# A change to a kernel

A Trainium2 kernel in Tile. Each change is traced through the code before it is run; then its result is given, and at the end why.

## The inputs

From the reference program:

~~~python
D_MODEL = 1024
BATCH = 1
SEQ = 1024
DEPTH = 2
GRID_W = 64
CTX_LEN = 256
HEAD_DIM = 64
ROPE_THETA = 10000.0
EPS = 1e-6
ATTN_SCALE = HEAD_DIM ** -0.5
Q_BLOCK = 128
ATT_WIDTH = D_MODEL // 2
ATT_HEADS = ATT_WIDTH // HEAD_DIM
ATT_KV_HEADS = ATT_HEADS // 4
ATT_GROUP = ATT_HEADS // ATT_KV_HEADS
ATT_KV_WIDTH = ATT_KV_HEADS * HEAD_DIM
POOL_WINDOWS = (2, 4, 8, 16)
POOL_WIDTH = D_MODEL // 4
POOL_GROUP_DIM = POOL_WIDTH // len(POOL_WINDOWS)
NA_WIDTH = D_MODEL // 4
NA_HEADS = NA_WIDTH // HEAD_DIM
NA_KH_MAX = 8
NA_KW = 16
MIX_WIDTH = ATT_WIDTH + POOL_WIDTH + NA_WIDTH
IN_SPLITS = (ATT_WIDTH, ATT_KV_WIDTH, ATT_KV_WIDTH, ATT_WIDTH,
             POOL_WIDTH, POOL_WIDTH,
             NA_WIDTH, NA_WIDTH, NA_WIDTH, NA_WIDTH)
IN_OFFSETS = tuple(int(o) for o in np.cumsum((0,) + IN_SPLITS))
IN_WIDTH = IN_OFFSETS[-1]
SPLIT_POINTS = IN_OFFSETS[1:-1]
kernel_name = "hybrid_parallel_heads_diffusion_block"
_drawn_inputs = setup_inputs
def setup_inputs(seed: int = 0) -> dict:
    key = jax.random.key(seed)
    ks = jax.random.split(key, 16)
    f32 = jnp.float32
    n = lambda k, shape: jax.random.normal(k, shape, f32)
    return {
        "x": n(ks[0], (BATCH, SEQ, D_MODEL)),
        "c": n(ks[1], (BATCH, D_MODEL)),
        "ctx": n(ks[2], (BATCH, CTX_LEN, D_MODEL)),
        "c_ctx": n(ks[3], (D_MODEL,)),
        "norm_gain": 1.0 + 0.02 * n(ks[4], (DEPTH, D_MODEL)),
        "w_mod": 0.5 * D_MODEL ** -0.5 * n(ks[5], (DEPTH, D_MODEL, 3 * D_MODEL)),
        "b_mod": 0.02 * n(ks[6], (DEPTH, 3 * D_MODEL)),
        "w_in": D_MODEL ** -0.5 * n(ks[7], (DEPTH, D_MODEL, IN_WIDTH)),
        "att_q_gain": 1.0 + 0.02 * n(ks[8], (DEPTH, HEAD_DIM)),
        "att_k_gain": 1.0 + 0.02 * n(ks[9], (DEPTH, HEAD_DIM)),
        "pool_w": POOL_GROUP_DIM ** -0.5 * n(ks[10], (DEPTH, len(POOL_WINDOWS), POOL_GROUP_DIM, POOL_GROUP_DIM)),
        "pool_scale": 1.0 + 0.02 * n(ks[11], (DEPTH, POOL_WIDTH)),
        "na_q_gain": 1.0 + 0.02 * n(ks[12], (DEPTH, HEAD_DIM)),
        "na_k_gain": 1.0 + 0.02 * n(ks[13], (DEPTH, HEAD_DIM)),
        "na_rpb": 0.1 * n(ks[14], (DEPTH, NA_HEADS, 2 * NA_KH_MAX - 1, 2 * NA_KW - 1)),
        "w_out": MIX_WIDTH ** -0.5 * n(ks[15], (DEPTH, MIX_WIDTH, D_MODEL)),
    }
def setup_inputs(seed=0):
    import zlib
    import numpy as np
    out = dict(_drawn_inputs(seed))
    spreads = {}
    factors = {'ctx': 5.203,
     'norm_gain': 8.0,
     'b_mod': 4.77,
     'att_q_gain': 8.0,
     'att_k_gain': 8.0,
     'pool_scale': 8.0,
     'na_q_gain': 8.0,
     'na_k_gain': 8.0,
     'na_rpb': 28.187}
    for name, (base, spread) in spreads.items():
        noise = np.random.default_rng([zlib.crc32(name.encode()), seed]).standard_normal(out[name].shape)
        drawn = base * np.exp(spread * noise) if base else spread * noise
        out[name] = __import__('jax').numpy.asarray(drawn.astype(out[name].dtype))
    for name, factor in factors.items():
        out[name] = (out[name] * factor).astype(out[name].dtype)
    return out
~~~

## The kernel

This version passes the check below. Parts that the changes do not touch are left out, as marked.

~~~python
from contextlib import ExitStack
import concourse.bass as bass
import concourse.tile as tile
from concourse import mybir
from concourse._compat import with_exitstack
F32 = mybir.dt.float32
F32R = mybir.dt.float32r
BF16 = mybir.dt.bfloat16
AF = mybir.ActivationFunctionType
ALU = mybir.AluOpType
AX = mybir.AxisListType
PSUM = bass.MemoryType.PSUM
DRAM = bass.MemoryType.DRAM
P = 128
D = 1024
SEQ = 1024
CTX = 256
NT = SEQ + CTX
DEPTH = 2
KT = D // P
NTL = SEQ // P
NTT = NT // P
HD = 64
EPS = 1e-6
NEG = -1e30
PB = 7
QB = 7
GA_SHIFTS = [[(), (0, 1), (2, 3), ()], [(4, 5), (6, 7), (8, 9), ()], [(10, 11), (12, 13), (14, 15), ()], [(16, 17), (18, 19), (), ()], [(), (), (), ()]]
C_AQ, C_AK, C_AG, C_BZ, C_NQ, C_NV, C_NG = 0, 512, 768, 1280, 1792, 2304, 2560
POOL_W = (2, 4, 8, 16)
RPB_PAD = 64
RPB_H = 15 * 31
RPB_S = 2 * RPB_PAD + DEPTH * 4 * RPB_H
def na_keys(j):
    if j < 2:
        return 0, 4, 6 - 2 * j
    if j < 6:
        return j - 2, 5, None
    return 4, 4, 14 - 2 * j
# ... lines 40 to 42 left out
    def __init__(self):
        self.q = []
    def later(self, k, fn):
        self.q.append((k, fn))
    def tick(self):
        due = [fn for k, fn in self.q if k <= 0]
        self.q = [(k - 1, fn) for k, fn in self.q if k > 0]
        for fn in due:
            fn()
    def flush(self):
        while self.q:
            self.tick()
# ... lines 55 to 62 left out
):
    nc = tc.nc
    PE, ACT, DVE, POOL, SP = nc.tensor, nc.scalar, nc.vector, nc.gpsimd, nc.sync
    def pool(name, bufs=1, space=None, side=None):
        kw = {}
        if space is not None:
            kw["space"] = space
        if space is not DRAM:
            kw["reuse_waits"] = "tile"
        if side is not None:
            kw["side"] = side
        return tc.tile_pool(name=name, bufs=bufs, **kw)
# ... lines 75 to 80 left out
    ps_b = [pss.tile([P, 512], F32, name=f"ps_b{i}") for i in range(3)]
    ps_c = pss.tile([P, 512], F32, name="ps_c")
# ... lines 83 to 85 left out
    def use_banks(kind):
        wide.px.close()
        wp_ = wide.px.enter_context(pool(f"psw{wide.b}_{wide.n}", 1, PSUM))
        n, w = (4, 512) if kind == "one" else (2, 1024)
        wide.t = [wp_.tile([P, w], F32, name=f"ps_w{i}") for i in range(n)]
    def ps_wide(name):
        wide.n += 1
        return wide.t[wide.n % len(wide.t)]
    ps_pair = ps_bank = ps_wide
    def ps_one(name):
        wide.b += 1
        return ps_b[wide.b % 3]
    def ps_acc(name):
        return ps_c
    def dt_(shape, name, dt=F32):
        return dram.tile(shape, dt, name=name)
# ... lines 102 to 112 left out
    ident = const.tile([P, P], F32, name="ident")
    SP.dma_start(out=ident, in_=k_ident)
    ones = const.tile([P, 64], F32, name="ones")
    DVE.memset(ones, 1.0)
    onec = const.tile([P, 1], F32, name="onec")
    DVE.memset(onec, 1.0)
    cmask = const.tile([P, 64], F32, name="cmask")
    SP.dma_start(out=cmask, in_=k_mask)
    edge = const.tile([P, 2, 16], F32, name="edge")
    gcol = const.tile([P, 4, DEPTH], F32, name="gcol")
    def load_gains():
        for i, g in enumerate((na_k_gain, att_k_gain, att_q_gain, na_q_gain)):
            for hf in range(2):
                SP.dma_start(out=gcol[hf * 64:(hf + 1) * 64, i, :], in_=g.rearrange("l d -> d l"))
        DVE.tensor_scalar(out=gcol[:, 2:4], in0=gcol[:, 2:4], scalar1=0.125, scalar2=None, op0=ALU.mult)
    hh = const.tile([P, KT, NT], F32R, name="hh")
    hl = const.tile([P, KT, NT], F32R, name="hl")
    cvec = const.tile([P, KT, 2], F32, name="cvec")
    acol = const.tile([P, DEPTH, 2, KT], F32, name="acol")
    bcol = const.tile([P, DEPTH, 2, KT], F32, name="bcol")
    nbcol = const.tile([P, DEPTH, 2, KT], F32, name="nbcol")
    def rsqrt(v, n, tag):
        t = small.tile([P, n], F32, tag=tag + "t", name="rs_t")
        y = small.tile([P, n], F32, tag=tag + "y", name="rs_y")
        a = small.tile([P, n], F32, tag=tag + "a", name="rs_a")
        ACT.activation(out=t, in_=v, func=AF.Ln)
        ACT.activation(out=y, in_=t, func=AF.Exp, scale=-0.5)
        DVE.tensor_tensor(out=a, in0=y, in1=y, op=ALU.mult)
        DVE.scalar_tensor_tensor(out=a, in0=a, scalar=-0.5, in1=v, op0=ALU.mult, op1=ALU.mult)
        DVE.scalar_tensor_tensor(out=y, in0=a, scalar=1.5, in1=y, op0=ALU.add, op1=ALU.mult)
        return y
    def sigmoid(dst, src):
        ACT.activation(out=dst, in_=src, func=AF.Exp, scale=-1.0)
        ACT.activation(out=dst, in_=dst, func=AF.Ln, bias=onec)
        ACT.activation(out=dst, in_=dst, func=AF.Exp, scale=-1.0)
    def mod_part(l, c0, wpool, wbufs):
        st = _Env()
        def step(k):
            if k == 0:
                st.b = wpool.tile([P, 256], F32, name="bmod")
# ... lines 153 to 156 left out
            t = wpool.tile([P, D], F32, name="wmod", bufs=wbufs)
# ... lines 158 to 161 left out
            if k == KT - 1:
                m = wpool.tile([P, 256], F32, name="msb")
                for n in range(4):
                    r = slice(32 * n, 32 * n + 2)
                    DVE.tensor_tensor(out=m[r], in0=st.ps[r, 0:256], in1=st.b[r], op=ALU.add)
                    SP.dma_start(out=modd[l][:, c0 + n * 256:c0 + (n + 1) * 256], in_=m[r])
        return [lambda k=k: step(k) for k in range(KT)]
    def mod_cols(l):
        g = small.tile([P, KT], F32, tag="gcol", name="gcol")
        SP.dma_start(out=g, in_=norm_gain[l].rearrange("(k p) -> p k", p=P))
        for v in range(2):
            SP.dma_start(out=bcol[:, l, v, :], in_=modd[l][v, 0:D].rearrange("(k p) -> p k", p=P))
            s = small.tile([P, KT], F32, tag="scol", name="scol")
            SP.dma_start(out=s, in_=modd[l][v, D:2 * D].rearrange("(k p) -> p k", p=P))
            DVE.scalar_tensor_tensor(out=acol[:, l, v, :], in0=s, scalar=1.0, in1=g, op0=ALU.add, op1=ALU.mult)
            DVE.tensor_scalar(out=nbcol[:, l, v, :], in0=bcol[:, l, v, :], scalar1=-1.0, scalar2=None, op0=ALU.mult)
    def rows3(t):
        return t.rearrange("p (k c) -> p k c", c=P)
    def h_norm(n, hp=None):
        ss = small.tile([P, 4], F32, tag="lnss", name="lnss")
        xts, outs = [], []
        def add(xt):
            o = rows3(hp.tile([P, D], F32, name="xn", bufs=4)) if hp else hl[:, :, NTL * P:(NTL + 1) * P]
            i = len(xts)
            xts.append(xt)
            outs.append(o if hp else xt)
            ACT.activation(out=o, in_=xt, func=AF.Square, accum_out=ss[:, i:i + 1])
        def done():
            vv = small.tile([P, 4], F32, tag="lnv", name="lnv")
            DVE.tensor_scalar(out=vv[:, :n], in0=ss[:, :n], scalar1=1.0 / D, scalar2=EPS, op0=ALU.mult, op1=ALU.add)
            y = rsqrt(vv[:, :n], n, "ln")
            for i, xt in enumerate(xts):
                DVE.tensor_scalar(out=outs[i], in0=xt, scalar1=y[:, i:i + 1], scalar2=None, op0=ALU.mult)
            return outs
        return add, done
    def h_norm_all(xts):
        add, done = h_norm(len(xts))
        for xt in xts:
            add(xt)
        return done()
    def h_steps(l, t0, xns, hp, tname="htmp"):
# ... lines 203 to 205 left out
        def step(k):
            ps = ps_one("ps_ht")
            for i in range(n):
                PE.transpose(ps[:, i * P:(i + 1) * P], xns[i][:, k, :], ident)
            a, b, nb = acol[:, l, v, k:k + 1], bcol[:, l, v, k:k + 1], nbcol[:, l, v, k:k + 1]
            dst = hh[:, k, t0 * P:t0 * P + w]
            ACT.activation(out=dst, in_=ps[:, :w], func=AF.Identity, scale=a, bias=b)
            tmp = hp.tile([P, 512], F32, name=tname, bufs=2)
            POOL.tensor_scalar(out=tmp[:, :w], in0=dst.bitcast(F32), scalar1=1.0, scalar2=nb, op0=ALU.mult, op1=ALU.add)
            DVE.scalar_tensor_tensor(out=hl[:, k, t0 * P:t0 * P + w], in0=ps[:, :w], scalar=a, in1=tmp[:, :w],
                                     op0=ALU.mult, op1=ALU.subtract)
        return [lambda k=k: step(k) for k in range(KT)]
    def x_rows(t):
        return x[0, t * P:(t + 1) * P, :] if t < NTL else ctx_in[0, (t - NTL) * P:(t - NTL + 1) * P, :]
    def split_w(pair, raw, cols):
        ACT.activation(out=pair[0][:, cols], in_=raw, func=AF.Copy)
        DVE.tensor_tensor(out=pair[1][:, cols], in0=raw, in1=pair[0][:, cols].bitcast(F32), op=ALU.subtract)
    CHUNKS = ((0, 4), (4, 4), (8, 2))
# ... lines 224 to 230 left out
    def load_x(t0, n, tiles):
        for i, xt in enumerate(tiles):
            SP.dma_start(out=xt, in_=rows3(x_rows(t0 + i)))
        return tiles
    x0 = load_x(0, 4, [rows3(pm.tile([P, D], F32, name="xt", bufs=8)) for _ in range(4)])
    vrow = pm.tile([40, P], F32, name="vrow")
# ... lines 237 to 239 left out
    sel = pm.tile([P, 2], F32, name="sel")
    SP.dma_start(out=sel, in_=k_sel)
    def mod_load(j):
        blk = stg.tile([P, KT, 256], F32, name="wmod", bufs=4)
        for i in range(2):
            SP.dma_start(out=blk[:, :, i * P:(i + 1) * P],
                         in_=w_mod[0, :, i * D + j * P:i * D + (j + 1) * P].rearrange("(k p) c -> p k c", p=P))
        return blk
    def mod_rows(blk):
        ps = ps_acc("ps_mod")
        for k in range(KT):
            g = k % 4 * 32
            PE.matmul(ps[g:g + 32, 0:256], csel[:, k, :], blk[:, k, :], start=(k < 4), stop=(k >= 4))
        m = pm.tile([P, 256], F32, name="mrows", bufs=2)
        ACT.activation(out=m, in_=ps[:, 0:256], func=AF.Copy)
        return m
    def mod_set(j, m):
        ps = ps_one("ps_sel")
        for i in range(2):
            PE.matmul(ps[:, 2 * i:2 * i + 2], m[:, i * P:(i + 1) * P], sel, start=True, stop=True)
        DVE.tensor_scalar(out=acol[:, 0, :, j], in0=ps[:, 2:4], scalar1=vcol[:, 32 + j:33 + j], scalar2=vcol[:, 16 + j:17 + j],
                          op0=ALU.add, op1=ALU.mult)
        DVE.tensor_scalar(out=bcol[:, 0, :, j], in0=ps[:, 0:2], scalar1=vcol[:, 24 + j:25 + j], scalar2=None, op0=ALU.add)
        DVE.tensor_scalar(out=nbcol[:, 0, :, j], in0=bcol[:, 0, :, j], scalar1=-1.0, scalar2=None, op0=ALU.mult)
# ... lines 264 to 266 left out
    vcol = pm.tile([P, 40], F32, name="vcol")
    DVE.tensor_copy(vcol, ps[:, 0:40])
    DVE.tensor_scalar(out=vcol[:, 32:40], in0=vcol[:, 32:40], scalar1=1.0, scalar2=None, op0=ALU.add)
    csig = pm.tile([P, 16], F32, name="csig")
# ... lines 271 to 273 left out
    csel = pm.tile([P, KT, 32], F32, name="csel")
# ... lines 275 to 277 left out
    def emit_bias(kz):
        z = kz.tile([64, RPB_PAD], F32, name="rpbz")
        DVE.memset(z, 0.0)
        SP.dma_start(out=rpbd[:, 0:RPB_PAD], in_=z)
        SP.dma_start(out=rpbd[:, RPB_S - RPB_PAD:], in_=z)
        SP.dma_start(out=rpbd[:, RPB_PAD:RPB_S - RPB_PAD],
                     in_=na_rpb.rearrange("l h a b -> (l h a b)").unsqueeze(0).to_broadcast([64, DEPTH * 4 * RPB_H]))
    def head(src, h, kind, cols):
        return src[h // 2, kind, h % 2 * 64:(h % 2 + 1) * 64, cols]
    def load_parts(t, src, h, cols, top=0):
        for kind in range(2):
            i = kind ^ top
            SP.dma_start(out=t[i * 64:(i + 1) * 64].bitcast(F32), in_=head(src, h, kind, cols))
    for l in range(DEPTH):
# ... lines 292 to 302 left out
        def fill(n=1):
            for _ in range(n):
                if todo:
                    todo.pop(0)()
        def load_w_tile(cols, k):
            wh = wp.tile([P, 512], F32R, name="wh", bufs=9)
            wl = wp.tile([P, 512], F32R, name="wl", bufs=9)
            raw = wp.tile([P, 512], F32, name="wraw", bufs=4)
            o = 0
            for c0, w in cols:
                SP.dma_start(out=raw[:, o:o + w], in_=w_in[l, k * P:(k + 1) * P, c0:c0 + w])
                o += w
            split_w((wh, wl), raw[:, :o], slice(0, o))
            return wh, wl
        def load_w(cols):
            return [load_w_tile(cols, k) for k in range(KT)]
        def proj_tok(W, t, n, off=0):
            ps = ps_bank("ps_tok")
            ts_ = slice(t * P, (t + 1) * P)
            for k in range(KT):
                wh, wl = W[k]
                a, b = hh[:, k, ts_], hl[:, k, ts_]
                PE.matmul(ps[:, :n], a, wh[:, off:off + n], start=(k == 0), stop=False)
                PE.matmul(ps[:, :n], a, wl[:, off:off + n], start=False, stop=False)
                PE.matmul(ps[:, :n], b, wh[:, off:off + n], start=False, stop=(k == KT - 1))
            return ps
        def feat_step(ps, W, k, f, t0, n):
            wh, wl = W[k]
            fs, ts_ = slice(f * P, (f + 1) * P), slice(t0, t0 + n)
            PE.matmul(ps[:, :n], wh[:, fs], hh[:, k, ts_], start=(k == 0), stop=False)
            PE.matmul(ps[:, :n], wh[:, fs], hl[:, k, ts_], start=False, stop=False)
            PE.matmul(ps[:, :n], wl[:, fs], hh[:, k, ts_], start=False, stop=(k == KT - 1))
        def proj_feat(W, f, t0, n, bank=None):
            ps = (bank or ps_bank)("ps_feat")
            for k in range(KT):
                feat_step(ps, W, k, f, t0, n)
            return ps
        def silu_to(dst, ps, n, s=None):
            s = s or wp.tile([P, 512], F32, name="sig", bufs=2)
            sigmoid(s[:, :n], ps)
            DVE.tensor_tensor(out=dst, in0=ps, in1=s[:, :n], op=ALU.mult)
        ntok = SEQ if last else NT
        L = ntok + (24 if last else 32)
        streams = [(0, 8, SEQ)] + ([] if last else [(SEQ, 24 + SEQ, CTX)])
        def pool_mix(f):
            z = zt[:, f]
            sa = pb.tile([P, NT + 32], F32, name="sa", tag="sa")
            sb = pb.tile([P, NT + 32], F32, name="sb", tag="sb")
            pl = pb.tile([P, NT], F32, name="pl")
# ... lines 352 to 366 left out
        def pool_out(f, pl):
            wbd = pb.tile([P, P], F32, name="wbd", bufs=2)
# ... lines 369 to 371 left out
            psc = pb.tile([P, 1], F32, name="psc", bufs=2)
# ... lines 373 to 379 left out
        def pool_in(f, t0, n, ps):
            if f < 2:
                o = t0 + (8 if t0 < SEQ else 24)
                ACT.activation(out=zt[:, f, o:o + n], in_=ps[:, :n], func=AF.Copy)
            else:
                silu_to(ub[:, f - 2, t0:t0 + n], ps[:, :n], n)
        if l:
            W = early_w + [load_w_tile([(C_BZ, 512)], k) for k in range(2, KT)]
# ... lines 388 to 403 left out
        else:
            W = []
            banks = [ps_bank("ps_feat") for _ in range(4)]
            rows = None
            x1 = [rows3(pm.tile([P, D], F32, name="xt", bufs=8)) for _ in range(4)]
            for j in range(KT + 4):
# ... lines 410 to 425 left out
                if j == KT:
                    SP.dma_start(out=edge, in_=k_edge)
                    x2 = load_x(NTL, 2, [rows3(pm.tile([P, D], F32, name="xt", bufs=8)) for _ in range(2)])
# ... lines 429 to 439 left out
        if l:
            av = lp.tile([P, NTT, 128], F32, name="av")
        nv = lp.tile([P, NTT, 256], F32, name="nv")
        if not l:
            av = lp.tile([P, NTT, 128], F32, name="av")
# ... lines 445 to 447 left out
        zt = pb.tile([P, 2, NT + 32], F32, name="zt")
        ub = pb.tile([P, 2, NT], F32, name="ub")
# ... lines 450 to 471 left out
        if l == 0:
# ... lines 473 to 475 left out
            for c0 in (0, D, 2 * D):
                todo += mod_part(1, c0, modp, 2)
            todo.append(lambda: mod_cols(1))
        pb = pbx.enter_context(pool(f"pc{l}", side=left))
        if l == 0:
            emit_bias(pb)
        pl = pool_mix(0)
        W = load_w([(C_NG, 256)])
        if l == 0:
            load_gains()
        for t in range(ntq):
            ps = proj_tok(W, t, 256)
            g = wp.tile([P, 512], F32, name="gate", bufs=2)
# ... lines 489 to 496 left out
        W = load_w([(C_AK, 256), (C_NV, 256)])
        ipx = ExitStack()
        def open_ip():
            env.ip = ipx.enter_context(pool(f"ip{l}", side=left))
            ip = env.ip
            cs, sn = [ip.tile([P, NTL, 64], F32, name=n) for n in ("cos", "sin")]
# ... lines 503 to 505 left out
            for nm, gain in (("k", att_k_gain), ("q", att_q_gain)):
                g = ip.tile([P, 64], F32, name="g" + nm)
# ... lines 508 to 510 left out
                ct = ip.tile([P, NTL, 64], F32, name="ct" + nm)
                st = ip.tile([P, NTL, 64], F32, name="st" + nm)
# ... lines 513 to 522 left out
        def qk_norm(ps, nh, t, rope):
            ip = env.ip
            w = nh * 64
            sq = ip.tile([P, 512], F32, name="sq", bufs=2)
            ACT.activation(out=sq[:, :w], in_=ps, func=AF.Square)
            ss = small.tile([P, 8], F32, tag="qss", name="qss")
            DVE.reduce_sum(out=ss[:, :nh], in_=sq[:, :w].rearrange("p (h d) -> p h d", d=64), axis=AX.X)
            v = small.tile([P, 8], F32, tag="qv", name="qv")
            DVE.tensor_scalar(out=v[:, :nh], in0=ss[:, :nh], scalar1=1.0 / HD, scalar2=EPS, op0=ALU.mult, op1=ALU.add)
            y = rsqrt(v[:, :nh], nh, "qk")
            xn = ip.tile([P, 512], F32, name="qkn", bufs=3)
# ... lines 534 to 539 left out
            r = ip.tile([P, 512], F32, name="qkr", bufs=3)
            r2 = ip.tile([P, 512], F32, name="qkr2", bufs=1)
# ... lines 542 to 548 left out
                for hf in range(2):
                    POOL.tensor_tensor(out=rv[:, :, a, hf, :], in0=xv[:, :, a, 1 - hf, :],
                                       in1=sv[:, a, hf, :].unsqueeze(1).to_broadcast([P, nh, 16]), op=ALU.mult)
            POOL.tensor_tensor(out=r[:, :w], in0=r[:, :w], in1=r2[:, :w], op=ALU.add)
            return r
        def qk_store(xr, np_, t, gain, dst):
            ps = ps_one("ps_qk").rearrange("p (a b) -> p a b", a=4)
            for i in range(np_):
                PE.transpose(ps[:, i, :], xr[:, i * P:(i + 1) * P], ident)
            hi = env.ip.tile([P, 4, P], F32R, name="qkhi", bufs=3)
            lo = env.ip.tile([P, 4, P], F32R, name="qklo", bufs=3)
            ts_ = slice(t * P, (t + 1) * P)
            if gain is None:
                ACT.activation(out=hi[:, :np_], in_=ps[:, :np_], func=AF.Copy)
                DVE.tensor_tensor(out=lo[:, :np_], in0=ps[:, :np_], in1=hi[:, :np_].bitcast(F32), op=ALU.subtract)
            else:
                ACT.activation(out=hi[:, :np_], in_=ps[:, :np_], func=AF.Identity, scale=gain)
                DVE.scalar_tensor_tensor(out=lo[:, :np_], in0=ps[:, :np_], scalar=gain, in1=hi[:, :np_].bitcast(F32),
                                         op0=ALU.mult, op1=ALU.subtract)
            for kind, part in enumerate((lo, hi)):
                SP.dma_start(out=dst[:, kind, :, ts_].rearrange("i p t -> p i t"), in_=part[:, :np_].bitcast(F32))
        open_ip()
        for t in list(range(NTL, NTT)) + list(range(NTL)):
            ps = proj_tok(W, t, 512)
            ACT.activation(out=av[:, t, :], in_=ps[:, 128:256], func=AF.Copy)
            ACT.activation(out=nv[:, t, :], in_=ps[:, 256:512], func=AF.Copy)
            lat = t < NTL
            xr = qk_norm(ps[:, 0:128], 2, t, "k" if lat else None)
            fill()
            lag.later(2, lambda xr=xr, t=t, lat=lat: qk_store(xr, 1, t, None if lat else env.gc["ak"], kad))
            lag.tick()
        W = load_w([(C_AQ, 512)])
        for t in range(ntq):
            ps = proj_tok(W, t, 512)
            lat = t < NTL
            xr = qk_norm(ps, 8, t, "q" if lat else None)
            fill()
            lag.later(2, lambda xr=xr, t=t, lat=lat: qk_store(xr, 4, t, None if lat else env.gc["aq"], qad))
            lag.tick()
        W = load_w([(C_NQ, 512)])
        for t in range(NTT):
            if t < ntq:
                ps = proj_tok(W, t, 512)
                xr = qk_norm(ps, 8, t, None)
                lag.later(2, lambda xr=xr, t=t: qk_store(xr, 2, t, env.gc["nq"], qnd))
                lag.later(2, lambda xr=xr, t=t: qk_store(xr[:, 256:512], 2, t, env.gc["nk"], knd))
                fill()
            else:
                ps = proj_tok(W, t, 256, 256)
                xr = qk_norm(ps[:, 0:256], 4, t, None)
                lag.later(2, lambda xr=xr, t=t: qk_store(xr, 2, t, env.gc["nk"], knd))
            lag.tick()
        W = load_w([(C_AG, 512)])
        gates = []
        def gate_tok(t):
            ps = proj_tok(W, t, 512)
            g = wp.tile([P, 512], F32, name="gate", bufs=2)
            silu_to(g, ps, 512)
            SP.dma_start(out=agc[t - NTL], in_=g)
        def gate_out(ps, f, t0, n, s=None):
            g = s or wp.tile([P, 512], F32, name="gate", bufs=2)
            silu_to(g, ps, 512, s)
            SP.dma_start(out=agd[f, :, t0:t0 + n], in_=g)
        def gate_feat(f, t0, n):
            gate_out(proj_feat(W, f, t0, n, ps_one if f == 3 else None), f, t0, n)
        gates = [lambda t=t: gate_tok(t) for t in range(NTL, ntq)]
        gates += [lambda f=f, t0=t0, n=n: gate_feat(f, t0, n) for f in range(4) for t0, n in chunks[:2]]
        for g in gates[:2]:
            g()
            lag.tick()
        lag.flush()
        fill(len(todo))
        pmx.close()
        ipx.close()
        akx, attx = ExitStack(), ExitStack()
        ak_ = akx.enter_context(pool(f"attk{l}", side=left))
        tab_bufs = [(ak_.tile([P, 14, 64], F32, name=f"ntab{i}"), ak_.tile([P, 10, 64], F32, name=f"itab{i}")) for i in range(2)]
        def kst():
            return ak_.tile([P, NT], F32R, name="kst", bufs=6)
        def load_high(src, h):
            k1 = kst()
            for i in range(2):
                SP.dma_start(out=k1[i * 64:(i + 1) * 64].bitcast(F32), in_=head(src, h, 1, slice(0, NT)))
            return k1
        def load_gk(g):
            k1, k2 = load_high(kad, g), kst()
            SP.dma_start(out=k2[64:128].bitcast(F32), in_=head(kad, g, 0, slice(0, NT)))
            POOL.memset(k2[0:64].bitcast(F32), 0.0)
            POOL.memset(k2[0:1].bitcast(F32), 1.0)
            return k1, k2
        def na_table(h):
            T, I = tab_bufs[h % 2]
            for qr in range(2):
                off = RPB_PAD + (l * 4 + h) * RPB_H + (1 - qr) * 31 + 15
                SP.dma_start(out=T[qr * 64:(qr + 1) * 64],
                             in_=bass.AP(rpbd.tensor, rpbd.offset + off, [[RPB_S - 1, 64], [31, 14], [1, 64]]))
            DVE.tensor_tensor(out=T, in0=T, in1=cmask.unsqueeze(1).to_broadcast([P, 14, 64]), op=ALU.add)
        def na_inner(h):
            T, I = tab_bufs[h % 2]
            ACT.activation(out=I, in_=T[:, 2:12], func=AF.Copy)
            POOL.memset(I[0:64, 8:10], NEG)
            POOL.memset(I[64:128, 0:1], NEG)
            POOL.memset(I[64:128, 9:10], NEG)
        def load_nq(h, c0, n):
            t = ak_.tile([P, 512], F32R, name="nq", tag="q", bufs=QB)
            load_parts(t[:, :n], qnd, h, slice(c0, c0 + n), 1 - h % 2)
            return t
        cur = {}
        def na_keys_load(pr):
            heads = (2 * pr, 2 * pr + 1)
            k1 = [load_high(knd, h) for h in heads]
            k2 = kst()
            SP.dma_start(out=k2.bitcast(F32), in_=knd[pr, 0])
            cur["k", pr] = [(k1[hi], k2[hi * 64:(hi + 1) * 64]) for hi in range(2)]
        def na_tables(pr):
            for h in range(2):
                na_table(2 * pr + h)
        def na_inners(pr):
            for h in range(2):
                na_inner(h)
        def na_q(pr, cc):
            cur["q", pr, cc] = [load_nq(2 * pr + hi, cc * 512, 512 if cc < 2 else 256) for hi in range(2)]
        na_keys_load(0)
        na_q(0, 0)
        na_tables(0)
        for g in gates[2:-1]:
            g()
        def store_u(f, t0, n, u, eng=DVE):
            dst = hh[:, f, t0:t0 + n]
            ACT.activation(out=dst, in_=u, func=AF.Copy)
            eng.tensor_tensor(out=hl[:, f, t0:t0 + n], in0=u, in1=dst.bitcast(F32), op=ALU.subtract)
        def pool_u(f, t0, n):
            u = ap_.tile([P, 512], F32, name="fin", tag="fin", bufs=4)
            SP.dma_start(out=u[:, :n], in_=upd[f, :, t0:t0 + n])
            store_u(4 + f, t0, n, u[:, :n])
        def pair_unit(t, f, qs, ks, kbase, vs, k0, nk, tabs, gsrc):
            nl = nk * P
            base = 768 - nl
            nt = nk + 2
            tiles = [k0 + i for i in range(nk)] + [NTL, NTL + 1]
            st = _Env()
            st.s, st.p, st.pt = [None] * 2, [None] * 2, [None] * 2
            def scores(hi):
                q1, q2 = qs(hi)
                k1, k2 = ks[hi]
                S = ps_pair("ps_s")
                segs = [(base, k0 * P, 512 - base), (512, k0 * P + 512 - base, 256)] if nk else []
                segs.append((768, SEQ, 256))
                for o, kc, n in segs:
                    kc -= kbase
                    PE.matmul(S[:, o:o + n], q1, k1[:, kc:kc + n], start=True, stop=False)
                    PE.matmul(S[:, o:o + n], q2, k2[:, kc:kc + n], start=False, stop=True)
                m = small.tile([P, 1], F32, tag="m2", name="m2")
                DVE.reduce_max(out=m, in_=S[:, 768:1024], axis=AX.X)
                if nk:
                    m1 = small.tile([P, 1], F32, tag="m1", name="m1")
                    DVE.tensor_tensor_reduce(out=S[:, base:768], in0=S[:, base:768], in1=tabs[hi], scale=1.0, scalar=m,
                                             op0=ALU.add, op1=ALU.max, accum_out=m1)
                    m = m1
                nm = small.tile([P, 1], F32, tag="nm", name="nm")
                DVE.tensor_scalar(out=nm, in0=m, scalar1=-1.0, scalar2=None, op0=ALU.mult)
                st.s[hi] = S, nm
            def weights(hi):
                if hi == 0:
                    st.gate = ap_.tile([P, P], F32, name="ngate", bufs=3)
                    SP.dma_start(out=st.gate, in_=gsrc)
                    st.rg = ap_.tile([P, P], F32, name="rg", bufs=3)
                S, nm = st.s[hi]
                p = ap_.tile([P, 1024], F32, name="prob", tag="prob", bufs=PB)
                sm = small.tile([P, 1], F32, tag="sm", name="sm")
                ACT.activation(out=p[:, base:1024], in_=S[:, base:1024], func=AF.Exp, bias=nm, accum_out=sm)
                r = small.tile([P, 1], F32, tag="rr", name="rr")
                DVE.reciprocal(out=r, in_=sm)
                POOL.tensor_scalar(out=st.rg[:, hi * 64:(hi + 1) * 64], in0=st.gate[:, hi * 64:(hi + 1) * 64], scalar1=r,
                                   scalar2=0.0, op0=ALU.mult, op1=ALU.add)
                st.p[hi] = p
            def transposes(hi):
                p = st.p[hi]
                blocks = [p[:, base + i * P:base + (i + 1) * P] for i in range(nt)] + ([st.rg] if hi else [])
                pt = ap_.tile([P, 1024], F32, name="probt", tag="prob", bufs=PB)
                for i0 in range(0, len(blocks), 4):
                    part = blocks[i0:i0 + 4]
                    T = ps_one("ps_t")
                    for i, b in enumerate(part):
                        PE.transpose(T[:, i * P:(i + 1) * P], b, ident)
                    o = pt[:, i0 * P:(i0 + len(part)) * P]
                    ACT.activation(out=o, in_=T[:, :len(part) * P], func=AF.Copy)
                st.pt[hi] = pt
            def values():
                o_ps = ps_acc("ps_o")
                for i, kt in enumerate(tiles):
                    for hi in range(2):
                        PE.matmul(o_ps[hi * 64:(hi + 1) * 64, 0:P], vs(hi, kt), st.pt[hi][:, i * P:(i + 1) * P],
                                  start=(i == 0), stop=(i == nt - 1))
                u = ap_.tile([P, P], F32, name="una", bufs=2)
                DVE.tensor_tensor(out=u, in0=o_ps[:, 0:P], in1=st.pt[1][:, nt * P:(nt + 1) * P], op=ALU.mult)
                store_u(f, t * P, P, u, POOL)
            return scores, weights, transposes, values
        units, before = [], {}
        for h in range(2):
            before[2 + h] = [lambda h=h: na_inner(h)]
        def early(i, fn):
            before.setdefault(max(i, 0), []).append(fn)
        order = [0, 1, 6, 7, 4, 5, 2, 3] + list(range(NTL, ntq))
        for pr in range(2):
            s0 = len(units)
            units += [("n", pr, t) for t in order]
            early(s0, lambda pr=pr: na_q(pr, 1))
            if not last:
                early(s0 + 4, lambda pr=pr: na_q(pr, 2))
            if pr == 0:
                early(s0 + 3, lambda: na_keys_load(1))
                for h in range(2):
                    early(s0 + 5 + h, lambda h=h: na_table(2 + h))
                early(len(units) - 1, lambda: na_q(1, 0))
                for h in range(2):
                    early(len(units) + 1 + h, lambda h=h: na_inner(2 + h))
            else:
                early(s0 + 4, lambda: gk(0))
        if not last:
            for g in range(2):
                for pr in range(2):
                    early(len(units) - 2, lambda f=2 * g + pr: ctx_q(f))
                    units += [("c", 2 * g + pr, t) for t in range(NTL, NTT)]
        early(len(units) - 4, lambda: gk(1))
        for i, (f, (t0, n)) in enumerate([(f, c) for f in range(2) for c in chunks]):
            early(2 + 2 * i, lambda f=f, t0=t0, n=n: pool_u(f, t0, n))
        def ctx_q(f):
            cur["cq", f] = []
            for hi in range(2):
                t2 = ap_.tile([P, 2, CTX], F32R, name="cq", tag="fin", bufs=4)
                load_parts(t2[:, 0], qad, 2 * f + hi, slice(SEQ, NT))
                POOL.memset(t2[0:64, 1].bitcast(F32), 0.0)
                SP.dma_start(out=t2[64:128, 1].bitcast(F32), in_=head(qad, 2 * f + hi, 1, slice(SEQ, NT)))
                cur["cq", f].append(t2)
        def make_unit(kind, pr, t):
            if kind == "n":
                cc = t // 4
                qt = cur["q", pr, cc]
                ts_ = slice((t - 4 * cc) * P, (t - 4 * cc + 1) * P)
                if t < NTL:
                    k0, nk, tr = na_keys(t)
                    tabs = [[b.rearrange("p a k -> p (a k)") for b in tb] for tb in tab_bufs]
                    tb = [tabs[hi][1] if tr is None else tabs[hi][0][:, tr * 64:tr * 64 + nk * P] for hi in range(2)]
                else:
                    k0, nk, tb = 0, 0, None
                return pair_unit(t, 6 + pr, lambda hi: (qt[hi][:, ts_], qt[hi][hi * 64:(hi + 1) * 64, ts_]), cur["k", pr], 0,
                                 lambda hi, kt: nv[:, kt, (2 * pr + hi) * 64:(2 * pr + hi + 1) * 64], k0, nk, tb,
                                 ngd[t, :, pr * P:(pr + 1) * P])
            f, g = pr, pr // 2
            cq = cur["cq", f]
            ts_ = slice((t - NTL) * P, (t - NTL + 1) * P)
            return pair_unit(t, f, lambda hi: (cq[hi][:, 0, ts_], cq[hi][:, 1, ts_]), [gk(g)] * 2, 0,
                             lambda hi, kt: av[:, kt, g * 64:(g + 1) * 64], 0, 0, None,
                             agc[t - NTL, :, f * P:(f + 1) * P])
        gks = {}
        def gk(g):
            if g not in gks:
                gks[g] = load_gk(g)
            return gks[g]
        def ga_unit(cc, g, pr):
            f = 2 * g + pr
            cs = slice(cc * 512, (cc + 1) * 512)
            st = _Env()
            st.q1, st.q2, st.mx = [None] * 2, [None] * 2, [None] * 2
            st.p, st.acc = {}, [None] * 2
            def shift(i):
                hi, j = divmod(i, 10)
                if j == 0:
                    for lst in (st.q1, st.q2):
                        lst[hi] = ak_.tile([P, 512], F32R, name="gq", tag="q", bufs=QB)
                        load_parts(lst[hi], qad, 2 * f + hi, cs)
                    st.mx[hi] = small.tile([P, 4, 3], F32, tag="gmx", name="gmx")
                q1, mx = st.q1[hi], st.mx[hi]
                k1 = gk(g)[0]
                S = ps_one("ps_m")
                if j < 8:
                    qt, half = divmod(j, 2)
                    PE.matmul(S, q1[:, qt * P:(qt + 1) * P], k1[:, half * 512:(half + 1) * 512], start=True, stop=True)
                    DVE.reduce_max(out=mx[:, qt, half:half + 1], in_=S, axis=AX.X)
                    return
                q0 = 2 * (j - 8)
                for i in range(2):
                    PE.matmul(S[:, i * 256:(i + 1) * 256], q1[:, (q0 + i) * P:(q0 + i + 1) * P], k1[:, SEQ:NT], start=True, stop=True)
                DVE.reduce_max(out=mx[:, q0:q0 + 2, 2], in_=S.rearrange("p (a b) -> p a b", a=2), axis=AX.X)
                if j < 9:
                    return
                nn = small.tile([P, 4], F32R, tag="gnn", name="gnn")
                DVE.tensor_reduce(out=nn, in_=mx, op=ALU.max, axis=AX.X, negate=True)
                row = dt_([1, 512], "gmrow")
                SP.dma_start(out=row.rearrange("o (i p) -> (o p) i", p=P), in_=nn.bitcast(F32))
                SP.dma_start(out=st.q2[hi][0:1, :].bitcast(F32), in_=row)
            def scores(hi, kp):
                k1, k2 = gk(g)
                S = ps_pair("ps_st").rearrange("p (a b) -> p a b", a=2)
                for i in range(2):
                    kc = slice((2 * kp + i) * P, (2 * kp + i + 1) * P)
                    PE.matmul(S[:, i, :], k1[:, kc], st.q1[hi], start=True, stop=False)
                    PE.matmul(S[:, i, :], k2[:, kc], st.q2[hi], start=False, stop=True)
                p = ap_.tile([P, 2, 512], F32, name="gp", tag="prob", bufs=PB)
                ACT.activation(out=p, in_=S, func=AF.Exp)
                st.p[hi, kp] = p
                pf = p.rearrange("p a b -> p (a b)")
                if kp == 1:
                    st.acc[hi] = ap_.tile([P, 1024], F32, name="gacc", tag="prob", bufs=PB)
                    POOL.tensor_tensor(out=st.acc[hi], in0=st.p[hi, 0].rearrange("p a b -> p (a b)"), in1=pf, op=ALU.add)
                elif kp > 1:
                    eng = DVE if kp == 4 else POOL
                    eng.tensor_tensor(out=st.acc[hi], in0=st.acc[hi], in1=pf, op=ALU.add)
                if kp == 4:
                    DVE.tensor_tensor(out=st.acc[hi][:, 0:512], in0=st.acc[hi][:, 0:512], in1=st.acc[hi][:, 512:1024], op=ALU.add)
            def values(kp, i):
                if kp == 0 and i == 0:
                    st.o = ps_acc("ps_go")
                kt = 2 * kp + i
                for hi in range(2):
                    PE.matmul(st.o[hi * 64:(hi + 1) * 64, :], av[:, kt, g * 64:(g + 1) * 64], st.p[hi, kp][:, i, :],
                              start=(kt == 0), stop=(kt == NTT - 1))
                if kt == NTT - 1:
                    st.osb = ap_.tile([P, 512], F32, name="gosb", tag="fin", bufs=4)
                    ACT.activation(out=st.osb, in_=st.o, func=AF.Copy)
            def finish():
                s_ps = ps_one("ps_gs")
                for hi in range(2):
                    PE.matmul(s_ps[hi * 64:(hi + 1) * 64, :], ones, st.acc[hi][:, 0:512], start=True, stop=True)
                gt = ap_.tile([P, 512], F32, name="ggate", tag="fin", bufs=4)
                SP.dma_start(out=gt, in_=agd[f, :, cs])
                r0 = ap_.tile([P, 512], F32, name="gr0", tag="fin", bufs=4)
                ACT.activation(out=r0, in_=s_ps, func=AF.Ln)
                ACT.activation(out=r0, in_=r0, func=AF.Exp, scale=-1.0)
                t1 = ap_.tile([P, 512], F32, name="gt1", tag="fin", bufs=4)
                DVE.tensor_tensor(out=t1, in0=s_ps, in1=r0, op=ALU.mult)
                DVE.scalar_tensor_tensor(out=t1, in0=t1, scalar=-2.0, in1=r0, op0=ALU.add, op1=ALU.mult)
                POOL.tensor_tensor(out=gt, in0=gt, in1=st.osb, op=ALU.mult)
                DVE.scalar_tensor_tensor(out=t1, in0=t1, scalar=-1.0, in1=gt, op0=ALU.mult, op1=ALU.mult)
                store_u(f, cc * 512, 512, t1)
            return shift, scores, values, finish
        gunits = [ga_unit(cc, g, pr) for cc in range(2) for g in range(2) for pr in range(2)]
        NS = 20
        shifts = [lambda i=i: gunits[0][0](i) for i in range(NS)]
        use_banks("pair")
        first = make_unit(*units[0])
        for hi in range(2):
            first[0](hi)
        last_gate = 3, 512, 512
        ps_gate = proj_feat(W, *last_gate, ps_acc)
        wst.close()
        prex = ExitStack()
        pre = prex.enter_context(pool(f"pre{l}", side=right))
        ap_ = attx.enter_context(pool(f"attp{l}", side=right))
        prev = [None, None]
        nun = len(units)
        for n, u in enumerate(units + [None, None]):
            for fn in before.get(n, ()):
                fn()
            fns = (make_unit(*u) if n else first) if u else None
            p1, p2 = prev
            for hi in range(2):
                if fns and n:
                    fns[0](hi)
                if p1:
                    p1[2](hi)
                if fns:
                    fns[1](hi)
                if hi == 0 and shifts and n >= nun - (7 if last else 10):
                    shifts.pop(0)()
            for _ in range(2 if last and n >= nun - 1 else 1):
                if shifts and n >= nun - (7 if last else 10):
                    shifts.pop(0)()
            if n == 1:
                gate_out(ps_gate, *last_gate, tab_bufs[0][1].rearrange("p a k -> p (a k)")[:, 0:512])
            if p2:
                p2[3]()
            prev = [fns, p1]
        while shifts:
            shifts.pop(0)()
        wo = [(pre.tile([P, D], F32R, name="woh0"), pre.tile([P, D], F32R, name="wol0"))]
        for i in range(2):
            raw = pre.tile([P, 512], F32, name="woraw")
            SP.dma_start(out=raw, in_=w_out[l, 0:P, i * 512:(i + 1) * 512])
            split_w(wo[0], raw, slice(i * 512, (i + 1) * 512))
        nu = len(gunits)
        for i in range(nu):
            shift, scores, values, finish = gunits[i]
            pv = gunits[i - 1] if i else None
            nx = gunits[i + 1] if i + 1 < nu else None
            for kp in range(5):
                m = GA_SHIFTS[kp] if nx else [()] * 4
                lagv = None
                if kp:
                    lagv = lambda h, kp=kp: values(kp - 1, h)
                elif pv:
                    lagv = lambda h: pv[2](4, h)
                scores(0, kp)
                for j in m[0]:
                    nx[0](j)
                if lagv:
                    lagv(0)
                    lagv(1)
                for j in m[1]:
                    nx[0](j)
                scores(1, kp)
                for j in m[2]:
                    nx[0](j)
                for j in m[3]:
                    nx[0](j)
                if kp == 2 and pv:
                    pv[3]()
        gunits[-1][2](4, 0)
        gunits[-1][2](4, 1)
        akx.close()
        lay.close()
        opx, oprx = ExitStack(), ExitStack()
        op = opx.enter_context(pool(f"op{l}", side=left))
        def wo_tiles(k):
            return op.tile([P, D], F32R, name=f"woh{k}"), op.tile([P, D], F32R, name=f"wol{k}")
        if l:
            wo += [wo_tiles(k) for k in range(1, KT)]
            raws = [op.tile([P, D], F32, name=f"woraw{i}") for i in range(3)][::-1]
        else:
            raws = [op.tile([P, D], F32, name=f"woraw{i}") for i in range(2)]
            w7 = wo_tiles(KT - 1)
            wo += [wo_tiles(k) for k in range(1, KT - 1)] + [w7]
            raws.append(op.tile([P, D], F32, name="woraw2"))
        def load_wo(k):
            raw = raws[(k - 1) % 3]
            SP.dma_start(out=raw, in_=w_out[l, k * P:(k + 1) * P, :])
            split_w(wo[k], raw, slice(0, D))
# ... lines 977 to 983 left out
        gb = opr.tile([P, D], F32, name="gateb")
        y = opr.tile([P, D], F32, name="yg")
        def proj_out(t):
            ps = ps_pair("ps_y").rearrange("p (a b) -> p a b", a=2)
            ts_ = slice(t * P, (t + 1) * P)
            def step(k):
                oh, ol = wo[k]
                a, b = hh[:, k, ts_], hl[:, k, ts_]
                for i2 in range(2):
                    cs = slice(i2 * 512, (i2 + 1) * 512)
                    PE.matmul(ps[:, i2, :], a, oh[:, cs], start=(k == 0), stop=False)
                    PE.matmul(ps[:, i2, :], a, ol[:, cs], start=False, stop=False)
                    PE.matmul(ps[:, i2, :], b, oh[:, cs], start=False, stop=(k == KT - 1))
            return ps.rearrange("p a b -> p (a b)"), step
# ... lines 998 to 1000 left out
        for t0, n in ochunks:
# ... lines 1002 to 1005 left out
            for i in range(n):
                t = t0 + i
                ts_ = slice(t * P, (t + 1) * P)
                xt = opr.tile([P, D], F32, name="xr", bufs=4)
# ... lines 1010 to 1030 left out
                else:
                    ps, f = proj_out(t)
                    for k in range(KT):
# ... lines 1034 to 1036 left out
                        if not last and t == NTL - 1 and k == 3:
                            early_w = []
                            for j in range(2):
                                w2 = pre.tile([P, D], F32R, name=("woh0", "wol0")[j])
                                w2 = w2[:, 0:512], w2[:, 512:1024]
                                raw = pre.tile([P, 512], F32, name="woraw")
# ... lines 1043 to 1058 left out
def _constants():
# ... lines 1060 to 1065 left out
    for a, pos in enumerate((t // 64, t % 64)):
        ang = pos.astype(np.float32)[:, None] * inv[None, :]
        for hf in range(2):
            cos[:, a, hf] = np.cos(ang)
            sin[:, a, hf] = np.sin(ang) * np.float32(-1.0 if hf == 0 else 1.0)
    tok = lambda m: np.ascontiguousarray(m.reshape(NTL, P, 64).transpose(1, 0, 2))
    col = np.arange(64)
    c0 = np.clip(col - 8, 0, 48)
    okc = (col[None, :] >= c0[:, None]) & (col[None, :] < c0[:, None] + 16)
    mask = np.tile(np.where(okc, 0.0, NEG).astype(np.float32), (2, 1))
# ... lines 1076 to 1084 left out
_INS = ['x', 'c', 'ctx', 'c_ctx', 'norm_gain', 'w_mod', 'b_mod', 'w_in', 'att_q_gain', 'att_k_gain',
        'pool_w', 'pool_scale', 'na_q_gain', 'na_k_gain', 'na_rpb', 'w_out']
_OUTS = [((1, 1024, 1024), 'float32')]
def kernel(**inputs):
# ... lines 1089 to 1095 left out
    for name in _INS:
        a = _np.ascontiguousarray(inputs[name])
        arrays[f"in_{name}_dram"] = a
        args.append(nc.dram_tensor(f"in_{name}_dram", a.shape, _mybir.dt.from_np(a.dtype), kind="ExternalInput").ap())
    for name, a in _constants().items():
        arrays[f"in_{name}_dram"] = a
        args.append(nc.dram_tensor(f"in_{name}_dram", a.shape, _mybir.dt.from_np(a.dtype), kind="ExternalInput").ap())
    for i, (shape, dtype) in enumerate(_OUTS):
        dt = _mybir.dt.from_np(_np.dtype(dtype))
        args.append(nc.dram_tensor(f"out_{i}_dram", shape, dt, kind="ExternalOutput").ap())
# ... lines 1106 to 1111 left out
~~~

## The check

Each version is built for the chip and then run in the instruction-level simulator with its race detector on. The run must end, and the outputs must be finite and agree with the reference within bounds. A version can fail by a data race, a semaphore race, a deadlock, NaN or inf, wrong values, a read of memory that it has not written, or a refusal by the build. The simulator fills memory that was never written with NaN and refuses most reads of bytes that still belong to an earlier tile. Tile gives a tile its slot at its first write; tiles of one tag take their slots in the order in which the code first writes them, while other ready work may be reordered; a deadlock over slots is found when the kernel is built.

## Change 1, to the kernel above

~~~diff
--- before.py
+++ after.py
@@ -746,7 +746,7 @@
             return scores, weights, transposes, values
         units, before = [], {}
         for h in range(2):
-            before[2 + h] = [lambda h=h: na_inner(h)]
+            before[4 + h] = [lambda h=h: na_inner(h)]
         def early(i, fn):
             before.setdefault(max(i, 0), []).append(fn)
         order = [0, 1, 6, 7, 4, 5, 2, 3] + list(range(NTL, ntq))
~~~

### Trace

1. The diff has one hunk. `before[2 + h]` becomes `before[4 + h]` for h = 0, 1, so `na_inner(0)` moves from slot 2 to slot 4 and `na_inner(1)` from slot 3 to slot 5 of the unit loop. It touches `itab0` and `itab1` (each [128, 10, 64], 640 columns) as written, and `ntab0`, `ntab1` as read. No shape, pool, tag or semaphore is altered.

2. Other entries under the same keys come next. `early` uses `setdefault(max(i, 0), []).append(fn)`, so it appends after the new entries. For l = 0, `ntq` must exceed NTL for context tokens; `not last` adds `na_q(0, 2)` at slot 4 after `na_inner(0)`. The line `early(s0 + 5 + h, lambda h=h: na_table(2 + h))` with s0 = 0 puts `na_table(2)` at slot 5 and `na_table(3)` at slot 6.

3. Could `na_table(2)` overwrite `ntab0` before `na_inner(0)` copies it? `na_inner(0)` is issued in slot 4, `na_table(2)` in slot 5: copy first. `na_table(3)` rewrites `ntab1` in slot 6, after `na_inner(1)` in slot 5. Tile tracks the write-after-read on those tiles, so the copies take the old tables. Closed by the slot numbers.

4. The scratch use of `itab0` comes next: at `if n == 1`, `gate_out(ps_gate, *last_gate, tab_bufs[0][1]...[:, 0:512])` writes columns 0 to 511 of `itab0`, and a DMA stores them. `na_inner(0)` in slot 4 rewrites all 640 columns with `ACT.activation(out=I, in_=T[:, 2:12], ...)`. It follows the scratch in program order, and Tile orders the write behind the DMA read. No conflict arises there.

5. The readers of the inner tables are next. `order = [0, 1, 6, 7, 4, 5, 2, 3]`. `na_keys` gives a third value other than None for t = 0, 1, 6, 7 (6, 4, 2, 0), and None for t = 2 to 5. So units 0 to 3 take `tabs[hi][0]`, the `ntab` slices. Unit 4 has t = 4: `na_keys(4)` returns (2, 5, None), and `tb = [tabs[hi][1] if tr is None ...]` names `itab0` for hi = 0 and `itab1` for hi = 1.

6. Iteration n = 4 by hand. First `for fn in before.get(n, ())` runs `na_inner(0)` and writes `itab0`. Then `make_unit` builds unit 4. For hi = 0, `fns[0](0)` issues `tensor_tensor_reduce` with `in1=tabs[0]`, base = 768 - 640 = 128, 640 columns of `itab0`: written just before. For hi = 1, `fns[0](1)` issues the same with `in1=tabs[1]`, all 640 columns of `itab1`.

7. Has anything written `itab1` by then? Its only writer in the printed lines is `na_inner(h)` with h % 2 = 1: one ACT copy and three POOL memsets. The first call is `na_inner(1)`, now in `before[5]`, which runs at the start of iteration n = 5. The scratch of step 4 uses `tab_bufs[0]` only. The `na_inner(3)` call comes at `len(units) + 1 + 1`, after the first ten units. So in layer 0 the read of `itab1` at n = 4 precedes every write.

8. Might the scheduler move the write ahead? Dependencies follow the traced order: the read comes first, so the later write waits behind it as write-after-read. A tile gets its slot at its first write, and `itab1` has none yet at this read; what lies at its place is memory never written or bytes of an earlier pool's tile on the left side. The read therefore touches memory that is not its own valid data, on every schedule.

9. The second head pair: for l = 0, `units` holds 10 entries after pr 0, so `na_inner(2)` and `na_inner(3)` sit at slots 11 and 12, while the first inner reader of pr 1 is unit 10 + 4 = 14. Those stay ahead of their readers, unaffected. In layer 1 the pool `attk1` is new, and the same early read recurs.

10. Weighing: the certain fault is the read of `itab1` by unit 4, hi = 1, one slot before its first write. NaN values or wrong scores would only follow from that read, and no race is needed since the order itself is fixed. The forecast is a refused read of memory never written or still belonging to another tile, met in layer 0 at unit 4.

Verdict before the run: it reads memory that it has not written, or goes out of bounds (chance of passing: 3 in 100).

### Result

The version read memory that it had not written, or went out of bounds.

~~~text
RuntimeError: Attempt to read data for sbuf tensor itab1_3598 (id: 653) accessed memory that's potentially conflicting with
  - ctq_1518 (line 511, id: 220)
  - stq_1519 (line 512, id: 221)
~~~

## Trying a fix

Steps 6 to 8 found it: itab1_3598 is read by unit 4 while its bytes still belong to ctq_1518 (line 511) and stq_1519 (line 512). `before[4 + h]` puts `na_inner(1)` at 5. A repair must issue it by 4; sharing slot 4 keeps both calls delayed.

~~~diff
--- before.py
+++ after.py
@@ -747,5 +747,5 @@
         units, before = [], {}
         for h in range(2):
-            before[4 + h] = [lambda h=h: na_inner(h)]
+            before.setdefault(4, []).append(lambda h=h: na_inner(h))
         def early(i, fn):
             before.setdefault(max(i, 0), []).append(fn)
~~~

Both inner tables are now written before the scores of unit 4, their first reader, and before `na_table(2)` and `na_table(3)` rewrite the sources in slots 5 and 6. The scratch use of `itab0` at n == 1 still comes earlier. No tile or byte is added. The remaining risk is a second fault hidden by the first, which seems small, since the second pair is written at 11 and 12 or 9 and 10, ahead of units 14 or 12. Chance of passing: 95 in 100.

The patched version passed the check.

The run confirms that the read is gone and that no second fault hid behind it; the patched version was not run on a chip. The patch cures the fault, since `na_inner(1)` now precedes the scores of unit 4. It gives up one slot of that call's delay. The forecast's slots for the second pair, 11 and 12 or 9 and 10, and its units 14 and 12 rest on the left-out line that sets `ntq`. The second pair needs no mending.

## Why change 1 failed

The rule that decides the case comes from the check's text and the message: a tile gets its slot at its first write, so a read traced before that write meets bytes that were never written or still count as an earlier tile's. Before the change, slots 2 and 3 put both writes ahead of unit 4.

By the code a chip would add stale bytes in place of the bias and mask for that unit's second head: wrong scores (not run).

The trace in hindsight. The forecast was right, by the real cause. Steps 5 to 7 decided it, and they hold; the ten entries that step 9 counts for layer 0 rest on the left-out `ntq`. Step 8 left open whether the bytes were unwritten or an earlier tile's; the message settles it as earlier tiles, whose allocation is printed as `name="ct" + nm` and `name="st" + nm`. The message does not name the reading instruction or the layer; the reader at unit 4 of layer 0 is likely.

To carry over. When a change delays the writer of a table in a per-iteration schedule, work out from the visiting order which iteration first reads each copy, and check that every copy's write is issued ahead of that read, in that iteration or earlier.
